# A change to a kernel

A Trainium2 kernel in Tile for eight cores. Each change is traced through the code before it is run; then its result is given, and at the end why.

## The inputs

From the reference program:

~~~python
D_MODEL = 2048
BATCH = 1
SEQ = 512
DEPTH = 1
EPS = 1e-6
GM_HEADS = 8
GM_HEAD_DIM = 128
GM_W = GM_HEADS * GM_HEAD_DIM
GM_CHUNK = 128
ML_HEADS = 4
ML_QK_DIM = 128
ML_V_DIM = 256
ML_QK_W = ML_HEADS * ML_QK_DIM
ML_W = ML_HEADS * ML_V_DIM
ML_CHUNK = 128
ML_CONV = 4
MIX_W = GM_W + ML_W
SPLITS = [GM_W, GM_W, ML_QK_W, ML_QK_W, ML_W, ML_W, ML_HEADS, ML_HEADS]
PROJ_W = sum(SPLITS)
PEER_HEADS = 8
PEER_QDIM = 128
PEER_HALF = PEER_QDIM // 2
N_KEYS = 128
N_EXPERTS = N_KEYS * N_KEYS
PEER_TOPK = 16
PEER_TOKENS = 128
kernel_name = "hymba_gmlp_mlstm_peer_layer"
_drawn_inputs = setup_float32
def setup_float32(seed: int = 0) -> dict:
    key = jax.random.key(0)
    ks = jax.random.split(key, 24)
    f32 = jnp.float32
    nrm = lambda k, shp, s: jax.random.normal(k, shp, f32) * s
    gain = lambda k, n: 1.0 + 0.02 * jax.random.normal(k, (n,), f32)
    tri = jnp.tril(jnp.ones((GM_CHUNK, GM_CHUNK), f32))
    return {
        "x": jax.random.normal(ks[0], (BATCH, SEQ, D_MODEL), f32),
        "norm1_g": gain(ks[1], D_MODEL),
        "w_in": nrm(ks[2], (D_MODEL, PROJ_W), D_MODEL ** -0.5),
        "gm_vnorm_g": gain(ks[3], GM_W),
        "w_spatial": nrm(ks[4], (GM_HEADS, GM_CHUNK, GM_CHUNK), 0.5 * GM_CHUNK ** -0.5) * tri,
        "b_spatial": 1.0 + 0.01 * jax.random.normal(ks[5], (GM_HEADS, GM_CHUNK), f32),
        "ml_conv_w": nrm(ks[6], (ML_CONV, 2 * ML_QK_W), ML_CONV ** -0.5),
        "ml_conv_b": nrm(ks[7], (2 * ML_QK_W,), 0.01),
        "ml_b_i": nrm(ks[8], (ML_HEADS,), 0.1),
        "ml_b_f": jnp.linspace(3.0, 6.0, ML_HEADS, dtype=f32) + nrm(ks[9], (ML_HEADS,), 0.1),
        "gm_out_g": gain(ks[10], GM_W),
        "ml_out_g": gain(ks[11], ML_W),
        "w_out": nrm(ks[12], (MIX_W, D_MODEL), MIX_W ** -0.5),
        "norm2_g": gain(ks[13], D_MODEL),
        "peer_wq": nrm(ks[14], (D_MODEL, PEER_HEADS * PEER_QDIM), D_MODEL ** -0.5),
        "peer_k1": nrm(ks[15], (PEER_HEADS, N_KEYS, PEER_HALF), PEER_HALF ** -0.5),
        "peer_k2": nrm(ks[16], (PEER_HEADS, N_KEYS, PEER_HALF), PEER_HALF ** -0.5),
        "peer_u": nrm(ks[17], (N_EXPERTS, D_MODEL), D_MODEL ** -0.5),
        "peer_v": nrm(ks[18], (N_EXPERTS, D_MODEL), (PEER_HEADS * PEER_TOPK) ** -0.5),
        "final_g": gain(ks[19], D_MODEL),
    }
def setup_float32(seed=0):
    import zlib
    import numpy as np
    out = dict(_drawn_inputs(seed))
    spreads = {}
    factors = {'gm_vnorm_g': 64.0,
     'b_spatial': 64.0,
     'ml_conv_b': 8.0,
     'ml_b_i': 64.0,
     'gm_out_g': 19.48,
     'ml_out_g': 18.525,
     'norm2_g': 32.398,
     'final_g': 8.401}
    for name, (base, spread) in spreads.items():
        noise = np.random.default_rng([zlib.crc32(name.encode()), seed]).standard_normal(out[name].shape)
        drawn = base * np.exp(spread * noise) if base else spread * noise
        out[name] = __import__('jax').numpy.asarray(drawn.astype(out[name].dtype))
    for name, factor in factors.items():
        out[name] = (out[name] * factor).astype(out[name].dtype)
    return out
def setup_inputs():
    return {k: jnp.asarray(v).astype(jnp.bfloat16) for k, v in setup_float32(0).items()}
~~~

## The kernel

This version passes the check below.

~~~python
import numpy as np
import concourse.bass as bass
from concourse import mybir
from concourse.kernels.custom_comms.mesh import tile_mesh_allgather_device, tile_mesh_alltoall_device, tile_mesh_einops_device
BF = mybir.dt.bfloat16
F32 = mybir.dt.float32
U16 = mybir.dt.uint16
AF = mybir.ActivationFunctionType
AL = mybir.AluOpType
AX = mybir.AxisListType
GROUPS = [list(range(8))]
ALL = ("core_a", "core_b", "hbm")
EPS = 1e-6
def input_shard_spec():
    return {
        "peer_u": (ALL, None),
        "peer_v": (ALL, None),
        "peer_wq": (None, ALL),
        "peer_k1": (ALL, None, None),
        "peer_k2": (ALL, None, None),
        "w_out": (None, ALL),
        "norm2_g": (ALL,),
        "w_spatial": (ALL, None, None),
        "b_spatial": (ALL, None),
        "gm_vnorm_g": (ALL,),
        "gm_out_g": (ALL,),
        "ml_out_g": (ALL,),
    }
def kernel(tc, ins, outs):
    nc = tc.nc
    pid = nc.partition_id()
    hid = pid // 2
    qcol = (pid % 2) * 512 + hid * 128
    x = ins["x"][0]
    out = outs[0][0]
    w_in = ins["w_in"]
    selh_np = np.zeros((8, 4, 128), np.float32)
    for c in range(8):
        selh_np[c, c // 2, :] = 1.0
    selh_d = nc.inline_tensor(selh_np, name="selh_tab")
    sel_np = np.zeros((128, 2, 32), np.float32)
    for p in range(128):
        sel_np[p, 0, p % 16] = 1.0
        sel_np[p, 1, 16 + p % 16] = 1.0
    sel_d = nc.inline_tensor(sel_np.reshape(128, 64), name="sel_tab")
    s2_np = np.zeros((128, 128), np.float32)
    for p in range(128):
        for m in range(128):
            s2_np[p, m] = 1.0 if p % 16 == m % 16 else 0.0
    s2_d = nc.inline_tensor(s2_np, name="s2_tab")
    def ag(dst, src):
        tile_mesh_allgather_device(tc, dst, src, "R p f -> S p R f", replica_groups=GROUPS)
    def bc(cc, n, dst, src, pat="R p f -> S p R f", sizes=None):
        inc = cc.remote_dma_broadcast_einops(dst, src, remote_sem=cc.sems[n], repeat=pat, sizes=sizes)
        return lambda: cc.wait_inc(cc.sems[n], inc, acquire=[dst])
    import contextlib
    with contextlib.ExitStack() as es:
        cst = es.enter_context(tc.sbuf_pool(name="cst", bufs=1))
        ps = es.enter_context(tc.psum_pool(name="ps", bufs=8))
        wkr = es.enter_context(tc.sbuf_pool(name="wkr", bufs=4))
        ring = es.enter_context(tc.sbuf_pool(name="ring", bufs=25))
        bigp = es.enter_context(tc.sbuf_pool(name="bigp", bufs=2))
        es.enter_context(tc.manual_schedule())
        def rt(shape, dt, name):
            return ring.tile(shape, dt, name=name, tag="ring")
        def ut(name):
            return rt([128, 2048], BF, name)
        def pt(shape, dt, name):
            return ps.tile(shape, dt, name=name, tag="ps")
        pha = contextlib.ExitStack()
        pa = pha.enter_context(tc.sbuf_pool(name="pa", bufs=1))
        wk = pha.enter_context(tc.sbuf_pool(name="wka", bufs=1))
        ident = cst.tile([128, 128], BF, name="ident")
        identf = cst.tile([128, 128], F32, name="identf")
        onesf = cst.tile([128, 128], F32, name="onesf")
        nc.vector.memset(onesf[:], 1.0)
        nc.gpsimd.affine_select(identf[:], onesf[:], [[-1, 128]], compare_op=AL.is_equal, fill=0.0, base=0, channel_multiplier=1)
        nc.vector.tensor_copy(ident[:], identf[:])
        onesb = pa.tile([128, 128], BF, name="onesb")
        nc.vector.memset(onesb[:], 1.0)
        warm = pa.tile([128, 512], BF, name="warm")
        nc.vector.memset(warm[:], 0.0)
        epsa = cst.tile([128, 1], F32, name="epsa")
        nc.vector.memset(epsa[:], EPS)
        mhalf = cst.tile([128, 4], F32, name="mhalf")
        nc.vector.memset(mhalf[:], -0.5)
        ecst = cst.tile([128, 16], F32, name="ecst")
        nc.vector.memset(ecst[:], float(np.e))
        small = pa.tile([32, 128], BF, name="small")
        nc.vector.memset(small[:], 0.0)
        g1r = pa.tile([16, 128], BF, name="g1r")
        nc.scalar.dma_start(g1r[:], ins["norm1_g"][:].rearrange("(k p) -> k p", p=128))
        bif = pa.tile([4, 2], BF, name="bif")
        nc.scalar.dma_start(bif[:, 0:1], ins["ml_b_i"][:].unsqueeze(1))
        nc.scalar.dma_start(bif[:, 1:2], ins["ml_b_f"][:].unsqueeze(1))
        nc.scalar.dma_start(small[0:1, :], ins["gm_out_g"][:].unsqueeze(0))
        nc.scalar.dma_start(small[1:2, :], ins["ml_out_g"][:].unsqueeze(0))
        nc.scalar.dma_start(small[4:5, :], ins["b_spatial"][:, :])
        xs = [ut(f"xs{i}") for i in range(4)]
        wmv = pa.tile([128, 16, 136], BF, name="wmv")
        wgv = rt([128, 16, 128], BF, "wgv")
        wqk = rt([128, 16, 128], BF, "wqk")
        wu = rt([128, 16, 128], BF, "wu")
        wo = rt([128, 16, 128], BF, "wo")
        wout = pa.tile([128, 16, 256], BF, name="wout")
        xres = pa.tile([128, 4, 256], BF, name="xres")
        def wload(dst, col):
            nc.sync.dma_start(dst, w_in[:, bass.ds(col, 128)].rearrange("(k p) c -> p k c", p=128))
        for i in range(4):
            nc.sync.dma_start(xs[i][:], x[i * 128:(i + 1) * 128, :])
            if i == 1:
                wload(wmv[:, :, 0:128], pid * 128 + 3072)
                nc.sync.dma_start(wmv[:, :, 128:136], w_in[:, 5120:5128].rearrange("(k p) c -> p k c", p=128))
        wload(wqk[:], qcol + 2048)
        wload(wo[:], pid * 128 + 4096)
        wload(wgv[:], pid * 128 + 1024)
        wload(wu[:], pid * 128)
        cw = ins["ml_conv_w"]
        nc.gpsimd.dma_start(small[8:12, :], cw[:, bass.ds(qcol, 128)])
        cb = ins["ml_conv_b"][:].unsqueeze(0)
        nc.gpsimd.dma_start(small[12:13, :], cb[:, bass.ds(qcol, 128)])
        nc.gpsimd.dma_start(small[2:4, :], ins["norm2_g"][:].rearrange("(p a) -> a p", a=2))
        selh = pa.tile([4, 128], F32, name="selh")
        nc.gpsimd.dma_start(selh[:], selh_d[bass.ds(pid, 1)].rearrange("a b c -> (a b) c"))
        wsp = pa.tile([128, 128], BF, name="wsp")
        nc.gpsimd.dma_start(wsp[:], ins["w_spatial"][0])
        gvbc = pa.tile([128, 128], BF, name="gvbc")
        nc.gpsimd.dma_start(gvbc[:], ins["gm_vnorm_g"][:].unsqueeze(0).to_broadcast([128, 128]))
        kk12 = pa.tile([128, 128], BF, name="kk12")
        nc.gpsimd.dma_start(kk12[:, 0:64], ins["peer_k1"][0])
        nc.gpsimd.dma_start(kk12[:, 64:128], ins["peer_k2"][0])
        iota128 = cst.tile([128, 128], BF, name="iota128")
        nc.gpsimd.iota(iota128[:], [[1, 128]], base=0, channel_multiplier=0, allow_small_or_imprecise_dtypes=True)
        def rsq(dst, src, scale, eps, n=4):
            t = wkr.tile([128, n], F32, name="rsq_t")
            nc.vector.tensor_scalar(t[:], src, scale, eps, op0=AL.mult, op1=AL.add)
            nc.gpsimd.tensor_tensor(dst, t[:], mhalf[:, 0:n], op=AL.pow)
        def rsq_act(dst, src, scale, bias):
            t = wkr.tile([128, 4], F32, name="rsqa_t")
            nc.scalar.activation(t[:], src, AF.Ln, scale=scale, bias=bias)
            nc.scalar.activation(dst, t[:], AF.Exp, scale=-0.5)
        uT = []
        un = {}
        def after(d, ins):
            tc.add_manual_dep(d.ins, ins.ins.name, mybir.DependencyInfo(mybir.DependencyClass.Sync, mybir.DependencyReason.DATA), reason="bulk load behind an exchange")
        def load_un(e, gate=None):
            un[e] = ut("un")
            d = nc.sync.dma_start(un[e][:], ins["peer_u"][e * 128:(e + 1) * 128, :])
            if gate is not None:
                after(d, gate)
        pend = []
        fst = [0]
        def fpe(n):
            for _ in range(n):
                e, hh = fst[0] // 2, fst[0] % 2
                if e > 15:
                    return
                fst[0] += 1
                if hh == 0:
                    uT.append(rt([128, 16, 128], BF, "uTe"))
                p = pt([128, 8, 128], BF, "ptu")
                for k in range(8):
                    nc.tensor.transpose(p[:, k, :], un[e][:].rearrange("p (r c a) -> p r a c", r=8, a=2)[:, (hh * 8 + k) // 2, k % 2], ident[:])
                pend.append((uT[e], hh, p))
        def fev(engs):
            for c in engs:
                if pend:
                    t, hh, p = pend.pop(0)
                    (nc.vector.tensor_copy if c == "v" else nc.scalar.copy)(t[:, hh * 8:hh * 8 + 8, :], p[:])
        def fill(engs):
            for c in engs:
                fpe(1)
                fev(c)
        nc.scalar.preload_act_table_set("natural_log_exp_and_others")
        p = pt([128, 512], F32, "pwarm")
        for _ in range(10):
            nc.tensor.matmul(p[:], warm[:, 0:128], warm[:], start=True, stop=True)
        g1T = pa.tile([128, 16], F32, name="g1T")
        p = pt([128, 16], BF, "pg1")
        nc.tensor.transpose(p[:], g1r[:], ident[0:16, 0:16])
        nc.vector.tensor_copy(g1T[:], p[:])
        xT = [rt([128, 4, 512], BF, f"xT{i}") for i in range(4)]
        ss1 = pa.tile([128, 4], F32, name="ss1")
        r1 = pa.tile([128, 4], F32, name="r1")
        junk = rt([128, 2048], BF, "junk")
        sst = pa.tile([128, 8], F32, name="sst")
        def proj(i, w, n, name, extra=()):
            p = pt([128, n], F32, name)
            for k in range(16):
                nc.tensor.matmul(p[:], xT[k // 4][:, k % 4, i * 128:(i + 1) * 128], w[:, k, :], start=(k == 0), stop=(k == 15))
                if k % 4 == 2 and k // 4 < len(extra):
                    extra[k // 4]()
            return p
        def sqs(i):
            nc.scalar.activation(junk[:], xs[i][:], AF.Square, accum_out=ss1[:, i:i + 1])
        def xtr(P):
            for m in range(4):
                p = pt([128, 4, 256], BF, "ptx")
                for ii in range(2):
                    for k in range(4):
                        nc.tensor.transpose(p[:, k, ii * 128:(ii + 1) * 128], xs[2 * P + ii][:, (4 * m + k) * 128:(4 * m + k + 1) * 128], ident[:])
                for k in range(4):
                    dst = xT[m][:, k, P * 256:(P + 1) * 256]
                    sc1 = g1T[:, 4 * m + k:4 * m + k + 1]
                    if m < 3 or P == 0:
                        nc.vector.tensor_scalar(dst, p[:, k, :], sc1, None, op0=AL.mult)
                    else:
                        nc.scalar.activation(dst, p[:, k, :], AF.Copy, scale=sc1)
        sqs(0)
        sqs(1)
        xtr(0)
        pmvs = [proj(i, wmv, 136, "pmv") for i in range(2)]
        sqs(2)
        sqs(3)
        xtr(1)
        rsq(r1[:], ss1[:], 1.0 / 2048, EPS)
        r1h = pa.tile([128, 4], F32, name="r1h")
        nc.vector.tensor_scalar(r1h[:], r1[:], 0.5, None, op0=AL.mult)
        nc.sync.dma_start(wout[:], ins["w_out"][:, :].rearrange("(k p) c -> p k c", p=128))
        nc.sync.dma_start(xres[:], x[:, bass.ds(pid * 256, 256)].rearrange("(i p) c -> p i c", p=128))
        for e in range(2):
            load_un(e)
        rhl = pa.tile([128, 2, 4], BF, name="rhl")
        nc.gpsimd.tensor_copy(rhl[:, 0], r1[:])
        nc.gpsimd.tensor_tensor(rhl[:, 1], r1[:], rhl[:, 0], op=AL.subtract)
        dg = wk.tile([128, 2, 4, 128], BF, name="dg")
        for z in range(2):
            nc.gpsimd.tensor_tensor(dg[:, z], ident[:].unsqueeze(1).to_broadcast([128, 4, 128]), rhl[:, z].unsqueeze(2).to_broadcast([128, 4, 128]), op=AL.mult)
        vml = pa.tile([128, 4, 129], BF, name="vml")
        nc.vector.memset(vml[:, :, 128:129], 1.0)
        gts = pa.tile([128, 4, 8], F32, name="gts")
        for i in range(4):
            p = pmvs[i] if i < 2 else proj(i, wmv, 136, "pmv")
            nc.vector.tensor_scalar(gts[:, i, :], p[:, 128:136], r1[:, i:i + 1], None, op0=AL.mult)
            nc.vector.tensor_scalar(vml[:, i, 0:128], p[:, 0:128], r1[:, i:i + 1], None, op0=AL.mult)
        biff = pa.tile([4, 2], F32, name="biff")
        nc.vector.tensor_copy(biff[:], bif[:])
        gth = pa.tile([128, 2, 4, 8], BF, name="gth")
        nc.vector.tensor_copy(gth[:, 0], gts[:])
        nc.vector.tensor_tensor(gth[:, 1], gts[:], gth[:, 0], op=AL.subtract)
        pq = pt([128, 512], F32, "pqk")
        def qk_mm(k0, k1):
            for k in range(k0, k1):
                nc.tensor.matmul(pq[:], wqk[:, k, :], xT[k // 4][:, k % 4, :], start=(k == 0), stop=(k == 15))
        qk_mm(0, 4)
        pgi = pt([4, 512], F32, "pgi")
        pgf = pt([4, 512], F32, "pgf")
        for dst, c in ((pgf, 4), (pgi, 0)):
            for i in range(4):
                for z in range(2):
                    nc.tensor.matmul(dst[:, i * 128:(i + 1) * 128], gth[:, z, i, c:c + 4], ident[:], start=(z == 0), stop=(z == 1))
        gr1 = rt([4, 2, 512], F32, "gr1")
        gr2 = rt([4, 2, 512], F32, "gr2")
        gr3 = rt([4, 2, 512], F32, "gr3")
        g_ab, g_mf, gF, gB, gA, gM = [g[:, z] for g in (gr1, gr2, gr3) for z in range(2)]
        nc.scalar.activation(g_ab, pgf[:], AF.Abs, bias=biff[:, 1:2])
        nc.scalar.activation(g_ab, g_ab, AF.Exp, scale=-1.0)
        nc.scalar.activation(g_ab, g_ab, AF.Ln, bias=1.0)
        nc.scalar.preload_act_table_set("exp_and_others")
        nc.vector.tensor_scalar(g_mf, pgf[:], biff[:, 1:2], 0.0, op0=AL.add, op1=AL.min)
        smT = pa.tile([128, 32], F32, name="smT")
        psm = pt([128, 32], BF, "psm")
        nc.tensor.transpose(psm[:, 0:13], small[0:13, :], ident[0:13, 0:13])
        nc.vector.tensor_copy(smT[:, 0:13], psm[:, 0:13])
        pR = pt([128, 512], F32, "pR")
        for z in range(2):
            nc.tensor.matmul(pR[:], onesb[:], dg[:, z].rearrange("p a b -> p (a b)"), start=(z == 0), stop=(z == 1))
        Rbc = pa.tile([128, 512], F32, name="Rbc")
        nc.scalar.copy(Rbc[:], pR[:])
        qk_mm(4, 16)
        nc.vector.tensor_tensor_scan(gB, g_mf, g_ab, 0.0, op0=AL.add, op1=AL.subtract)
        nc.vector.scalar_tensor_tensor(gA, pgi[:], biff[:, 0:1], gB, op0=AL.add, op1=AL.subtract)
        nc.vector.tensor_tensor_scan(gM, gA, gA, 0.0, op0=AL.max, op1=AL.max)
        nc.gpsimd.tensor_tensor(gF, gB, gM, op=AL.add)
        nc.gpsimd.tensor_scalar(gF, gF, -1.0, 26.0, op0=AL.mult, op1=AL.min)
        wsm = pa.tile([128, 128], BF, name="wsm")
        nc.gpsimd.affine_select(wsm[:], wsp[:], [[-1, 128]], compare_op=AL.is_ge, fill=0.0, base=0, channel_multiplier=1)
        gMs = rt([4, 2, 512], BF, "gMs")
        nc.scalar.copy(gMs[:, 0], gM)
        selhb = pa.tile([4, 128], BF, name="selhb")
        nc.vector.tensor_copy(selhb[:], selh[:])
        raw = wk.tile([128, 515], F32, name="raw")
        nc.vector.memset(raw[:, 0:3], 0.0)
        nc.vector.tensor_tensor(raw[:, 3:515], pq[:], Rbc[:], op=AL.mult)
        cvth = rt([128, 2, 512], F32, "cvth")
        nc.scalar.activation(cvth[:, 0], raw[:, 0:512], AF.Identity, scale=smT[:, 8:9], bias=smT[:, 12:13])
        nc.vector.tensor_tensor(gMs[:, 1], gM, gMs[:, 0], op=AL.subtract)
        for t in range(1, 4):
            nc.vector.scalar_tensor_tensor(cvth[:, 0], raw[:, t:t + 512], smT[:, 8 + t:9 + t], cvth[:, 0], op0=AL.mult, op1=AL.add)
        qkl = pa.tile([128, 512], BF, name="qkl")
        qkT = pa.tile([128, 2, 512], BF, name="qkT")
        sst_all = pa.tile([128, 8, 8], F32, name="sst_all")
        qk_all = bigp.tile([128, 8, 512], BF, name="qk_all", tag="big")
        ybig = bigp.tile([128, 2, 8, 512], BF, name="ybig", tag="big")
        cc1 = contextlib.ExitStack()
        cc = cc1.enter_context(tc.collective(replica_groups=GROUPS, shared_outs=[qk_all[:], sst_all[:], ybig[:]], sems=4))
        og = pa.tile([128, 4, 128], F32, name="og")
        def o_mm(i, extra=()):
            p = proj(i, wo, 128, "ppo", extra)
            nc.scalar.activation(og[:, i, :], p[:], AF.Tanh, scale=r1h[:, i:i + 1])
        o_mm(0)
        o_mm(1)
        nc.scalar.activation(gF, gF, AF.Exp)
        nc.scalar.activation(cvth[:, 1], cvth[:, 0], AF.Tanh, scale=0.5)
        pM = pt([128, 512], F32, "pM")
        for z in range(2):
            nc.tensor.matmul(pM[:], selhb[:], gMs[:, z], start=(z == 0), stop=(z == 1))
        pc = pt([128, 8], F32, "pc")
        def pcol(n, g, i):
            return lambda: nc.tensor.matmul(pc[:, n:n + 1], g[:, i * 128:(i + 1) * 128], selh[:, 0:1], start=True, stop=True)
        o_mm(2, [pcol(i, gA, i) for i in range(4)])
        o_mm(3)
        acol = pa.tile([128, 8], F32, name="acol")
        Wt = []
        def decay_w(j):
            n = 512 - 128 * j
            w_j = pa.tile([128, n], F32, name=f"W{j}")
            nc.vector.tensor_scalar(w_j[:], pM[:, 128 * j:512], acol[:, j:j + 1], 0.0, op0=AL.subtract, op1=AL.max)
            Wt.append(w_j)
        nc.vector.scalar_tensor_tensor(qkl[:], cvth[:, 1], 1.0, cvth[:, 0], op0=AL.add, op1=AL.mult)
        wait_qk = bc(cc, 3, qk_all[:], qkl[:])
        nc.vector.tensor_copy(acol[:, 0:4], pc[:, 0:4])
        for j in range(4):
            decay_w(j)
        for j in range(4):
            nc.scalar.activation(Wt[j][:], Wt[j][:], AF.Exp, scale=-1.0)
            nc.gpsimd.affine_select(Wt[j][:, 0:128], Wt[j][:, 0:128], [[1, 128]], compare_op=AL.is_ge, fill=0.0, base=0, channel_multiplier=-1)
        nc.scalar.preload_act_table_set("gelu_apprx_tanh_and_others")
        pws = pt([128, 2, 128], BF, "pws")
        nc.tensor.transpose(pws[:, 0], wsm[:], ident[:])
        nc.tensor.transpose(pws[:, 1], kk12[:], ident[:])
        wsT = pa.tile([128, 128], BF, name="wsT")
        kT12 = cst.tile([128, 128], BF, name="kT12")
        gv = pa.tile([128, 4, 128], F32, name="gv")
        gvg = pa.tile([128, 4, 128], F32, name="gvg")
        nml = pa.tile([128, 4, 128], F32, name="nml")
        Dc = pa.tile([128, 4], F32, name="Dc")
        Sb = []
        def sqa(y, i, dst):
            sq = wk.tile([128, 128], F32, name="sq", bufs=2)
            nc.scalar.activation(sq[:], y[:, i, :], AF.Square, accum_out=dst)
        def gv_mm(i):
            p = proj(i, wgv, 128, "pgv")
            nc.scalar.activation(gv[:, i, :], p[:], AF.Gelu_apprx_tanh, scale=r1[:, i:i + 1])
            jk = wk.tile([128, 128], F32, name="jk")
            nc.scalar.activation(jk[:], gv[:, i, :], AF.Square, accum_out=sst[:, i:i + 1])
            nc.gpsimd.tensor_tensor(gvg[:, i, :], gv[:, i, :], gvbc[:], op=AL.mult)
        for i in range(4):
            gv_mm(i)
        nc.scalar.copy(wsT[:], pws[:, 0])
        nc.scalar.copy(kT12[:], pws[:, 1])
        ug = pa.tile([128, 4, 128], F32, name="ug")
        def u_mm(i, extra=()):
            p = proj(i, wu, 128, "ppu", extra)
            nc.scalar.activation(ug[:, i, :], p[:], AF.Gelu_apprx_tanh, scale=r1[:, i:i + 1])
        wait_qk()
        qk_i = nc.vector.tensor_copy(qkT[:], qk_all[:, bass.ds(hid * 2, 2), :])
        for e in range(2, 5):
            load_un(e, qk_i)
        for j in range(4):
            n = 512 - 128 * j
            p = pt([128, n], F32, "pS")
            nc.tensor.matmul(p[:], qkT[:, 1, 128 * j:128 * j + 128], qkT[:, 0, 128 * j:512], start=True, stop=True)
            s_j = pa.tile([128, n], BF, name=f"S{j}")
            nc.vector.scalar_tensor_tensor(s_j[:], p[:], 0.25 * 128 ** -0.5, Wt[j][:], op0=AL.mult, op1=AL.mult)
            Sb.append(s_j)
        u_mm(0, [pcol(4 + i, gF, i) for i in range(4)])
        pns = []
        for i in range(4):
            p = pt([128, 129], F32, "pnum")
            for j in range(i + 1):
                nc.tensor.matmul(p[:], Sb[j][:, (i - j) * 128:(i - j + 1) * 128], vml[:, j, :], start=(j == 0), stop=(j == i))
            nc.vector.scalar_tensor_tensor(nml[:, i, :], og[:, i, :], 1.0, p[:, 0:128], op0=AL.add, op1=AL.mult)
            sqa(nml, i, sst[:, 4 + i:5 + i])
            pns.append(p)
        bc(cc, 0, sst_all[:], sst[:])()
        nc.vector.tensor_copy(acol[:, 4:8], pc[:, 4:8])
        for i in range(4):
            p = pns[i]
            nc.vector.scalar_tensor_tensor(Dc[:, i:i + 1], p[:, 128:129], -1.0, acol[:, 4 + i:5 + i], op0=AL.mult, op1=AL.max)
            dc_i = nc.vector.tensor_tensor(Dc[:, i:i + 1], p[:, 128:129], Dc[:, i:i + 1], op=AL.max)
        load_un(5, dc_i)
        u_mm(1)
        u_mm(2)
        u_mm(3)
        nc.scalar.preload_act_table_set("natural_log_exp_and_others")
        fpe(6)
        d2 = pa.tile([128, 4], F32, name="d2")
        nc.vector.scalar_tensor_tensor(d2[:], Dc[:], 4 * EPS * 256, Dc[:], op0=AL.mult, op1=AL.mult)
        sn2 = pa.tile([128, 4], F32, name="sn2")
        rn = pa.tile([128, 4], F32, name="rn")
        nc.vector.tensor_reduce(sn2[:], sst_all[:, bass.ds(hid * 2, 2), 4:8].rearrange("p r i -> p i r"), axis=AX.X, op=AL.add)
        nc.vector.tensor_tensor(sn2[:], sn2[:], d2[:], op=AL.add)
        rsq(rn[:], sn2[:], 1.0 / 256, 0.0)
        rv = pa.tile([128, 4], F32, name="rv")
        sv4 = pa.tile([128, 4], F32, name="sv4")
        sv_red = nc.vector.tensor_reduce(sv4[:], sst_all[:, :, 0:4].rearrange("p r i -> p i r"), axis=AX.X, op=AL.add)
        load_un(6, sv_red)
        load_un(7, sv_red)
        def head_norm(y, rr):
            yn = wk.tile([128, 4, 128], BF, name="yn", bufs=2)
            for i in range(4):
                if i < 2:
                    nc.vector.tensor_scalar(yn[:, i, :], y[:, i, :], rr[:, i:i + 1], None, op0=AL.mult)
                else:
                    nc.scalar.activation(yn[:, i, :], y[:, i, :], AF.Copy, scale=rr[:, i:i + 1])
            return yn
        def head_out(yn, gcol, nm):
            p = pt([128, 4, 128], BF, "pyt")
            for i in range(4):
                nc.tensor.transpose(p[:, i, :], yn[:, i, :], ident[:])
            yt = wk.tile([128, 512], BF, name="yt", bufs=2)
            nc.vector.tensor_scalar(yt[:], p[:].rearrange("p a b -> p (a b)"), gcol, None, op0=AL.mult)
            return bc(cc, 1 + nm, ybig[:, nm], yt[:])
        rsq_act(rv[:], sv4[:], 1.0 / 1024, epsa[:])
        ynm = head_norm(nml, rn)
        gvs = pa.tile([128, 4, 128], BF, name="gvs")
        wait_m = head_out(ynm, smT[:, 1:2], 1)
        nc.vector.tensor_tensor(gvs[:], gvg[:], rv[:].unsqueeze(2).to_broadcast([128, 4, 128]), op=AL.mult)
        fev("aa")
        pmx = pt([128, 4, 128], F32, "pmx")
        nc.tensor.matmul(pmx[:].rearrange("p a b -> p (a b)"), wsT[:], gvs[:].rearrange("p a b -> p (a b)"), start=True, stop=True)
        ygm = pa.tile([128, 4, 128], F32, name="ygm")
        ssg = pa.tile([128, 4], F32, name="ssg")
        rg = pa.tile([128, 4], F32, name="rg")
        for i in range(4):
            gm_i = nc.vector.scalar_tensor_tensor(ygm[:, i, :], pmx[:, i, :], smT[:, 4:5], ug[:, i, :], op0=AL.add, op1=AL.mult)
            sqa(ygm, i, ssg[:, i:i + 1])
        load_un(8, gm_i)
        rsq_act(rg[:], ssg[:], 1.0 / 128, epsa[:])
        fev("vv")
        ygn = head_norm(ygm, rg)
        fpe(4)
        wait_g = head_out(ygn, smT[:, 0:1], 0)
        fev("avav")
        fpe(3)
        fev("vava")
        wait_m()
        wait_g()
        cc1.close()
        x1 = cst.tile([128, 4, 256], F32, name="x1")
        pxs = [pt([128, 256], F32, "px1") for _ in range(4)]
        for i in range(4):
            nc.tensor.matmul(pxs[i][:], ident[:], xres[:, i, :], start=True, stop=False)
        wo_i = []
        for half in (1, 0):
            for i in range(4):
                for k in range(8):
                    d = nc.tensor.matmul(pxs[i][:], ybig[:, half, k, i * 128:(i + 1) * 128], wout[:, half * 8 + k, :], start=False, stop=(half == 0 and k == 7))
                wo_i.append(d)
            if half == 1:
                wq = rt([128, 16, 128], BF, "wq")
                after(nc.sync.dma_start(wq[:].rearrange("p (r a) c -> p r (a c)", a=2), ins["peer_wq"][:, :].rearrange("(r p a) c -> p r (a c)", p=128, a=2)), wo_i[0])
                load_un(9, wo_i[1])
                load_un(10, wo_i[1])
                load_un(11, wo_i[1])
                fill('av')
        ss2 = pa.tile([128, 4], F32, name="ss2")
        ss2_all = pa.tile([128, 8, 4], F32, name="ss2_all")
        h2T = bigp.tile([128, 2, 8, 512], BF, name="h2T", tag="big")
        cc2 = contextlib.ExitStack()
        cc = cc2.enter_context(tc.collective(replica_groups=GROUPS, shared_outs=[ss2_all[:], h2T[:]], sems=3))
        for i in range(4):
            jk = wk.tile([128, 256], F32, name="jk2", bufs=2)
            nc.scalar.activation(jk[:], pxs[i][:], AF.Square, accum_out=ss2[:, i:i + 1])
            nc.vector.tensor_copy(x1[:, i, :], pxs[i][:])
        bc(cc, 0, ss2_all[:], ss2[:])()
        fpe(4)
        s24 = pa.tile([128, 4], F32, name="s24")
        r2 = pa.tile([128, 4], F32, name="r2")
        s2_i = nc.vector.tensor_reduce(s24[:], ss2_all[:].rearrange("p r i -> p i r"), axis=AX.X, op=AL.add)
        load_un(12, s2_i)
        rsq_act(r2[:], s24[:], 1.0 / 2048, epsa[:])
        h2 = pa.tile([128, 4, 256], BF, name="h2")
        for i in range(4):
            if i % 2 == 0:
                nc.vector.tensor_scalar(h2[:, i, :], x1[:, i, :], r2[:, i:i + 1], None, op0=AL.mult)
            else:
                nc.scalar.activation(h2[:, i, :], x1[:, i, :], AF.Copy, scale=r2[:, i:i + 1])
        nc.scalar.preload_act_table_set("gelu_apprx_tanh_and_others")
        h2l = pa.tile([128, 2, 512], BF, name="h2l")
        waits = []
        for a in range(2):
            p = pt([128, 512], BF, "ph2")
            for i in range(4):
                nc.tensor.transpose(p[:, i * 128:(i + 1) * 128], h2[:, i, :].rearrange("p (c a) -> p a c", a=2)[:, a], ident[:])
            nc.vector.tensor_scalar(h2l[:, a, :], p[:], smT[:, 2 + a:3 + a], None, op0=AL.mult)
            waits.append(bc(cc, 1 + a, h2T[:, a], h2l[:, a, :]))
        fev("vava")
        fill("vavavav")
        for w in waits:
            w()
        cc2.close()
        KORD = [2 * r for r in range(8)] + [2 * r + 1 for r in range(8)]
        def h2k(kk):
            return h2T[:, kk % 2, kk // 2, :]
        pq = pt([128, 512], F32, "pqp")
        pu0 = pt([128, 512], F32, "pu0")
        for n, kk in enumerate(KORD):
            nc.tensor.matmul(pq[:], wq[:, kk, :], h2k(kk), start=(n == 0), stop=(n == 15))
            if n % 8 == 7:
                for m in range(n - 7, n + 1):
                    nc.tensor.matmul(pu0[:], uT[0][:, KORD[m], :], h2k(KORD[m]), start=(m == 0), stop=(m == 15))
        qpT = cst.tile([128, 512], BF, name="qpT")
        qp_done = nc.vector.tensor_copy(qpT[:], pq[:])
        sc = cst.tile([128, 2, 4, 128], F32, name="sc")
        def scores():
            for z in range(2):
                p = pt([128, 4, 128], F32, "psc")
                for i in range(4):
                    nc.tensor.matmul(p[:, i, :], qpT[64 * z:64 * z + 64, i * 128:(i + 1) * 128], kT12[64 * z:64 * z + 64, :], start=True, stop=True)
                nc.scalar.copy(sc[:, z], p[:])
        pha.close()
        pb = es.enter_context(tc.sbuf_pool(name="pb", bufs=1))
        wk = es.enter_context(tc.sbuf_pool(name="wkb", bufs=1))
        wk2 = es.enter_context(tc.sbuf_pool(name="wkc", bufs=2))
        for e in range(13, 16):
            load_un(e, qp_done)
        vs = []
        for e in range(16):
            v_e = ut("v_e")
            vs.append(v_e)
            if e < 8:
                d = nc.sync.dma_start(v_e[:], ins["peer_v"][e * 128:(e + 1) * 128, :])
                if e == 0:
                    tc.add_manual_dep(d.ins, qp_done.ins.name, mybir.DependencyInfo(mybir.DependencyClass.Sync, mybir.DependencyReason.DATA), reason="after the exchange")
            if e == 8:
                break
        act = pb.tile([128, 16, 512], BF, name="act")
        iota16 = cst.tile([128, 16], F32, name="iota16")
        nc.vector.tensor_copy(iota16[:], iota128[:, 0:16])
        def u_tile(j):
            p = pt([128, 512], F32, "pu")
            for kk in range(16):
                nc.tensor.matmul(p[:], uT[j][:, kk, :], h2k(kk), start=(kk == 0), stop=(kk == 15))
            nc.scalar.activation(act[:, j, :], p[:], AF.Gelu_apprx_tanh)
        def v_load():
            e = len(vs) - 1
            nc.sync.dma_start(vs[e][:], ins["peer_v"][e * 128:(e + 1) * 128, :])
            if e < 15:
                vs.append(rt([128, 2048], BF, "v_e"))
        NEG = -3.0e38
        def top16(vals, idxs, src, n):
            nc.vector.max(vals[:, 0:8], src)
            nc.vector.max_index(idxs[:, 0:8], vals[:, 0:8], src)
            rep = wk.tile([128, 256], F32, name="rep")
            nc.vector.match_replace(rep[:, 0:n], vals[:, 0:8], src, NEG)
            nc.vector.max(vals[:, 8:16], rep[:, 0:n])
            nc.vector.max_index(idxs[:, 8:16], vals[:, 8:16], rep[:, 0:n])
        Ls = [pb.tile([128, 2, 3, 16], BF, name=f"L{g}") for g in range(2)]
        Lrs = [pb.tile([128, 2, 3, 16], BF, name=f"Lr{g}") for g in range(2)]
        def route(i):
            L = Ls[i // 2][:, i % 2]
            v12 = wk.tile([128, 2, 16], F32, name="v12")
            ix = wk.tile([128, 2, 16], U16, name="ix")
            for z in range(2):
                top16(v12[:, z], ix[:, z], sc[:, z, i, :], 128)
            cand = wk.tile([128, 16, 16], F32, name="cand")
            nc.vector.tensor_tensor(cand[:], v12[:, 0].unsqueeze(2).to_broadcast([128, 16, 16]), v12[:, 1].unsqueeze(1).to_broadcast([128, 16, 16]), op=AL.add)
            sv = wk.tile([128, 16], F32, name="sv")
            pos = wk.tile([128, 16], U16, name="pos")
            top16(sv, pos, cand[:].rearrange("p a b -> p (a b)"), 256)
            sd = wk.tile([128, 16], F32, name="sd")
            nc.vector.tensor_scalar(sd[:], sv[:], sv[:, 0:1], None, op0=AL.subtract)
            ex = wk.tile([128, 16], F32, name="ex")
            nc.gpsimd.tensor_tensor(ex[:], ecst[:], sd[:], op=AL.pow)
            ixf = wk.tile([128, 2, 16], F32, name="ixf")
            nc.vector.tensor_copy(ixf[:], ix[:])
            rr = wk.tile([128, 2, 16], U16, name="rr")
            nc.vector.tensor_scalar(rr[:, 0], pos[:], 4, None, op0=AL.logical_shift_right)
            nc.vector.tensor_scalar(rr[:, 1], pos[:], 15, None, op0=AL.bitwise_and)
            rf = wk.tile([128, 2, 16], F32, name="rf")
            nc.vector.tensor_copy(rf[:], rr[:])
            for z in range(2):
                eq = wk.tile([128, 16, 16], F32, name="eq")
                nc.vector.tensor_tensor(eq[:], rf[:, z].unsqueeze(2).to_broadcast([128, 16, 16]), iota16[:].unsqueeze(1).to_broadcast([128, 16, 16]), op=AL.is_equal)
                nc.vector.tensor_tensor(eq[:], eq[:], ixf[:, z].unsqueeze(1).to_broadcast([128, 16, 16]), op=AL.mult)
                with nc.allow_low_precision(reason="indices below 128 are exact in bfloat16"):
                    nc.vector.tensor_reduce(L[:, z, :], eq[:], axis=AX.X, op=AL.add)
            zs = wk.tile([128, 2], F32, name="zs")
            nc.vector.tensor_reduce(zs[:, 0:1], ex[:], axis=AX.X, op=AL.add)
            nc.vector.reciprocal(zs[:, 1:2], zs[:, 0:1])
            nc.vector.tensor_scalar(L[:, 2, :], ex[:], zs[:, 1:2], None, op0=AL.mult)
        def send_lists(g):
            p = pt([16, 6, 128], BF, "pL")
            for c in range(6):
                nc.tensor.transpose(p[:, c, :], Ls[g][:, c // 3, c % 3, :], ident[:])
            Lt = wk.tile([16, 6, 128], BF, name="Lt")
            nc.scalar.copy(Lt[:], p[:])
            tile_mesh_alltoall_device(tc, Lrs[g][:].rearrange("p i c t -> p (i c) t"), Lt[:], "R k c (S t) -> S (R k) c t", replica_groups=GROUPS)
        ABs = {}
        def onehot(i):
            Lr = Lrs[i // 2][:, i % 2]
            A = wk.tile([128, 16, 128], BF, name="A")
            B = wk.tile([128, 16, 128], BF, name="B")
            nc.vector.tensor_tensor(A[:], iota128[:].unsqueeze(1).to_broadcast([128, 16, 128]), Lr[:, 0].unsqueeze(2).to_broadcast([128, 16, 128]), op=AL.is_equal)
            lf = wk.tile([128, 2, 16], F32, name="lf")
            nc.vector.tensor_copy(lf[:], Lr[:, 1:3])
            for t in range(16):
                nc.vector.tensor_scalar(B[:, t, :], iota128[:], lf[:, 0, t:t + 1], lf[:, 1, t:t + 1], op0=AL.is_equal, op1=AL.mult)
            ABs[i] = (A, B)
        Grs = [pb.tile([128, 8, 16, 16], BF, name=f"Gr{i}") for i in range(4)]
        def gmm(i):
            A, B = ABs[i]
            Gs = wk.tile([128, 8, 16, 16], BF, name="Gs")
            for q in range(4):
                p = pt([128, 4, 128], F32, "pG")
                for t in range(4):
                    nc.tensor.matmul(p[:, t, :], B[:, 4 * q + t, :], A[:, 4 * q + t, :], start=True, stop=True)
                nc.scalar.copy(Gs[:, :, :, 4 * q:4 * q + 4].rearrange("p s j t -> p t (s j)"), p[:])
            tile_mesh_alltoall_device(tc, Grs[i][:].rearrange("p r j t -> p r (j t)"), Gs[:].rearrange("p s j t -> p s (j t)"), replica_groups=GROUPS)
        def GA(i, j0, j1):
            a = act[:, j0:j1, i * 128:(i + 1) * 128].rearrange("p j (r t) -> p j r t", r=8)
            nc.vector.tensor_tensor(a, a, Grs[i][:, :, j0:j1, :].rearrange("p r j t -> p j r t"), op=AL.mult)
        nc.scalar.activation(act[:, 0, :], pu0[:], AF.Gelu_apprx_tanh)
        scores()
        route(0)
        route(1)
        for j in range(1, 6):
            u_tile(j)
            if j >= 3:
                fill('avav')
        send_lists(0)
        xo = pb.tile([128, 4, 256], F32, name="xo")
        tile_mesh_alltoall_device(tc, xo[:].rearrange("p i n -> p (i n)"), x1[:].rearrange("p i n -> p (i n)"), "R (S t) d -> S (R t) d", replica_groups=GROUPS)
        route(2)
        for j in range(6, 10):
            u_tile(j)
            v_load()
        onehot(0)
        gmm(0)
        route(3)
        onehot(1)
        for j in range(10, 12):
            u_tile(j)
            v_load()
        send_lists(1)
        u_tile(12)
        v_load()
        gmm(1)
        for j in range(13, 15):
            u_tile(j)
        v_load()
        onehot(2)
        GA(0, 0, 8)
        u_tile(15)
        nc.scalar.preload_act_table_set("natural_log_exp_and_others")
        gmm(2)
        GA(0, 8, 16)
        sel = cst.tile([128, 2, 32], BF, name="sel")
        selff = cst.tile([128, 64], F32, name="selff")
        nc.scalar.dma_start(selff[:], sel_d[:, :])
        s2m = cst.tile([128, 128], F32, name="s2m")
        nc.scalar.dma_start(s2m[:], s2_d[:, :])
        fgt = pb.tile([128, 256], BF, name="fgt")
        for q in range(8):
            nc.scalar.dma_start(fgt[16 * q:16 * q + 16, :], ins["final_g"][256 * q:256 * q + 256].unsqueeze(0).to_broadcast([16, 256]))
        onehot(3)
        nc.vector.tensor_copy(sel[:].rearrange("p a m -> p (a m)"), selff[:])
        vbig = bigp.tile([128, 4, 2048], BF, name="vbig", tag="big")
        ysbs = {}
        rvbs = {}
        pfs = {}
        def v_part(i, q):
            if q == 0:
                ysbs[i] = vbig[:, i % 2]
            if i == 3 and q == 3:
                for z in range(2):
                    c = 1536 + 256 * z
                    p = pt([128, 256], F32, "pvl")
                    for j in range(16):
                        nc.tensor.matmul(p[:], act[:, j, i * 128:(i + 1) * 128], vs[j][:, c:c + 256], start=(j == 0), stop=(j == 15))
                    nc.vector.tensor_copy(ysbs[i][:, c:c + 256], p[:])
                return
            p = pt([128, 512], F32, "pv")
            for j in range(16):
                nc.tensor.matmul(p[:], act[:, j, i * 128:(i + 1) * 128], vs[j][:, q * 512:(q + 1) * 512], start=(j == 0), stop=(j == 15))
            if q % 2 == 0:
                nc.vector.tensor_copy(ysbs[i][:, q * 512:(q + 1) * 512], p[:])
            else:
                nc.scalar.copy(ysbs[i][:, q * 512:(q + 1) * 512], p[:])
        def v_send(i, q0, q1):
            if i not in rvbs:
                rvbs[i] = vbig[:, 2 + i % 2]
            sl = slice(512 * q0, 512 * q1)
            if i < 3:
                tile_mesh_alltoall_device(tc, rvbs[i].rearrange("p (r n) -> p r n", r=8), ysbs[i], "R (S t) (c n) -> S (c t) R n", {"c": 8}, replica_groups=GROUPS)
            else:
                tile_mesh_alltoall_device(tc, rvbs[i][:, sl], ysbs[i][:, sl], "R (S t) d -> S (R t) d", replica_groups=GROUPS)
        def v_sum(i):
            yr = wk2.tile([128, 256], F32, name="yr")
            nc.vector.tensor_reduce(yr[:], rvbs[i].rearrange("p (r n) -> p n r", r=8), axis=AX.X, op=AL.add)
            nc.vector.tensor_tensor(yr[:], yr[:], xo[:, i, :], op=AL.add)
            pfs[i] = yr
        def v_red(i, q0, q1):
            if i not in pfs:
                pfs[i] = pt([128, 256], F32, "pf")
                nc.tensor.matmul(pfs[i][:], identf[:], xo[:, i, :], start=True, stop=False)
            for q in range(q0, q1):
                for z in range(2):
                    nc.tensor.matmul(pfs[i][32 * q:32 * q + 32, :], sel[:, z, :], rvbs[i][:, 512 * q + 256 * z:512 * q + 256 * z + 256], start=False, stop=(z == 1), tile_position=(0, 32 * q))
        fin = {}
        epst = cst.tile([128, 1], F32, name="epst")
        nc.vector.memset(epst[:], EPS)
        def final_a(i):
            jk = wk2.tile([128, 256], F32, name="jk3")
            ssf = wk2.tile([128, 1], F32, name="ssf")
            nc.scalar.activation(jk[:], pfs[i][:], AF.Square, accum_out=ssf[:])
            yf = wk2.tile([128, 256], F32, name="yf")
            nc.vector.tensor_tensor(yf[:], pfs[i][:], fgt[:], op=AL.mult)
            fin[i] = (yf, ssf)
        def final_b(i):
            yf, ssf = fin[i]
            p = pt([128, 1], F32, "pss")
            nc.tensor.matmul(p[:], s2m[:], ssf[:], start=True, stop=True)
            rf_ = wk2.tile([128, 2], F32, name="rfin")
            nc.scalar.activation(rf_[:, 0:1], p[:], AF.Ln, scale=1.0 / 2048, bias=epst[:])
            nc.scalar.activation(rf_[:, 1:2], rf_[:, 0:1], AF.Exp, scale=-0.5)
            of = wk2.tile([128, 256], BF, name="of")
            nc.vector.tensor_scalar(of[:], yf[:], rf_[:, 1:2], None, op0=AL.mult)
            oall = obig[:, i]
            pat = "R (a t) n -> S (R t) (a n)"
            if i < 3:
                tile_mesh_allgather_device(tc, oall, of[:], pat, {"t": 16}, replica_groups=GROUPS)
            else:
                bc(cl, 1, oall, of[:], pat, {"t": 16})()
                cl3.close()
            nc.sync.dma_start(out[128 * i:128 * i + 64, :], oall[0:64, :])
            nc.scalar.dma_start(out[128 * i + 64:128 * i + 128, :], oall[64:128, :])
        obig = bigp.tile([128, 4, 2048], BF, name="obig", tag="big")
        for i in range(4):
            for q in range(4):
                if q == 3 and i < 3:
                    GA(i + 1, 0, 8)
                    GA(i + 1, 8, 16)
                v_part(i, q)
                if i == 0 and q == 0:
                    gmm(3)
                if i > 0 and q == (0 if i == 3 else 1):
                    v_sum(i - 1)
                    final_a(i - 1)
                if i > 0 and q == (1 if i == 3 else 2):
                    final_b(i - 1)
                if i == 3 and q == 2:
                    v_send(3, 0, 3)
            if i < 3:
                v_send(i, 0, 4)
            else:
                cl3 = contextlib.ExitStack()
                cl = cl3.enter_context(tc.collective(replica_groups=GROUPS, shared_outs=[rvbs[3][:, 1536:], obig[:, 3]], sems=2))
                inc = cl.remote_dma_broadcast_einops(rvbs[3][:, 1536:], ysbs[3][:, 1536:], remote_sem=cl.sems[0], rearrange="R (S t) d -> S (R t) d")
                cl.wait_inc(cl.sems[0], inc, acquire=[rvbs[3][:, 1536:]])
        v_red(3, 0, 3)
        v_red(3, 3, 4)
        final_a(3)
        final_b(3)
~~~

## The check

Each version is built for the chip and then run in the instruction-level simulator with its race detector on. The run must end, and the outputs must be finite and agree with the reference within bounds. A version can fail by a data race, a semaphore race, a deadlock, NaN or inf, wrong values, a read of memory that it has not written, or a refusal by the build. The simulator fills memory that was never written with NaN and refuses most reads of bytes that still belong to an earlier tile. Tile gives a tile its slot at its first write; tiles of one tag take their slots in the order in which the code first writes them, while other ready work may be reordered; a deadlock over slots is found when the kernel is built.

## Change 1, to the kernel above

~~~diff
--- before.py
+++ after.py
@@ -148,12 +148,26 @@
             d = nc.sync.dma_start(un[e][:], ins["peer_u"][e * 128:(e + 1) * 128, :])
             if gate is not None:
                 after(d, gate)
+        def load_ub(e, gate):
+            un[e] = ut("unb")
+            v = un[e][:].rearrange("p (eb r i) -> p eb r i", eb=4, r=8)
+            for A in range(4):
+                for eb in range(4):
+                    r0 = e * 128 + 32 * eb
+                    d = nc.sync.dma_start(v[32 * A:32 * A + 32, eb], ins["peer_u"][r0:r0 + 32, :].rearrange("j (r A i) -> A j r i", A=4, i=64)[A])
+                    if A == 0 and eb == 0:
+                        after(d, gate)
+        def tr_ub(e):
+            t = rt([128, 16, 128], BF, "uTe")
+            uT.append(t)
+            for a in range(2):
+                nc.vector.transpose(t[:].rearrange("p (r a) (eb j) -> p a eb r j", a=2, eb=4)[:, a], un[e][:].rearrange("p (eb r i a) -> p a eb r i", eb=4, r=8, a=2)[:, a])
         pend = []
         fst = [0]
         def fpe(n):
             for _ in range(n):
                 e, hh = fst[0] // 2, fst[0] % 2
-                if e > 15:
+                if e > 12:
                     return
                 fst[0] += 1
                 if hh == 0:
@@ -488,6 +502,8 @@
             waits.append(bc(cc, 1 + a, h2T[:, a], h2l[:, a, :]))
         fev("vava")
         fill("vavavav")
+        fev("a")
+        assert not pend
         for w in waits:
             w()
         cc2.close()
@@ -514,8 +530,7 @@
         pb = es.enter_context(tc.sbuf_pool(name="pb", bufs=1))
         wk = es.enter_context(tc.sbuf_pool(name="wkb", bufs=1))
         wk2 = es.enter_context(tc.sbuf_pool(name="wkc", bufs=2))
-        for e in range(13, 16):
-            load_un(e, qp_done)
+        load_ub(13, qp_done)
         vs = []
         for e in range(16):
             v_e = ut("v_e")
@@ -593,12 +608,13 @@
             Lr = Lrs[i // 2][:, i % 2]
             A = wk.tile([128, 16, 128], BF, name="A")
             B = wk.tile([128, 16, 128], BF, name="B")
-            nc.vector.tensor_tensor(A[:], iota128[:].unsqueeze(1).to_broadcast([128, 16, 128]), Lr[:, 0].unsqueeze(2).to_broadcast([128, 16, 128]), op=AL.is_equal)
+            first = nc.vector.tensor_tensor(A[:], iota128[:].unsqueeze(1).to_broadcast([128, 16, 128]), Lr[:, 0].unsqueeze(2).to_broadcast([128, 16, 128]), op=AL.is_equal)
             lf = wk.tile([128, 2, 16], F32, name="lf")
             nc.vector.tensor_copy(lf[:], Lr[:, 1:3])
             for t in range(16):
                 nc.vector.tensor_scalar(B[:, t, :], iota128[:], lf[:, 0, t:t + 1], lf[:, 1, t:t + 1], op0=AL.is_equal, op1=AL.mult)
             ABs[i] = (A, B)
+            return first
         Grs = [pb.tile([128, 8, 16, 16], BF, name=f"Gr{i}") for i in range(4)]
         def gmm(i):
             A, B = ABs[i]
@@ -618,8 +634,6 @@
         route(1)
         for j in range(1, 6):
             u_tile(j)
-            if j >= 3:
-                fill('avav')
         send_lists(0)
         xo = pb.tile([128, 4, 256], F32, name="xo")
         tile_mesh_alltoall_device(tc, xo[:].rearrange("p i n -> p (i n)"), x1[:].rearrange("p i n -> p (i n)"), "R (S t) d -> S (R t) d", replica_groups=GROUPS)
@@ -627,7 +641,10 @@
         for j in range(6, 10):
             u_tile(j)
             v_load()
-        onehot(0)
+        tr_ub(13)
+        oh_i = onehot(0)
+        load_ub(14, oh_i)
+        load_ub(15, oh_i)
         gmm(0)
         route(3)
         onehot(1)
@@ -635,6 +652,8 @@
             u_tile(j)
             v_load()
         send_lists(1)
+        tr_ub(14)
+        tr_ub(15)
         u_tile(12)
         v_load()
         gmm(1)
~~~

### Trace

1. Hunks in order.
   - New `load_ub`: a ring tile `unb` [128, 2048] bf16, sixteen `nc.sync` DMAs, the first gated.
   - New `tr_ub`: a ring tile `uTe`, two VectorE block transposes, and an append to `uT`.
   - `fpe` stops at e > 12 instead of 15.
   - `fev("a")` and an assert come before the cc2 waits.
   - `load_un(13..15)` becomes `load_ub(13, qp_done)`.
   - `onehot` returns its first instruction.
   - The `fill('avav')` for j = 3..5 goes away.
   - `tr_ub(13)` and the loads of 14 and 15 stand around `onehot(0)`.
   - `tr_ub(14)` and `tr_ub(15)` stand after `send_lists(1)`.

2. Does `assert not pend` hold? Halves issued by `fpe`: 6, 4, 3, then 2 from `fill('av')`, 4, and 7 from `fill("vavavav")`, which makes 26. That is exactly e = 0..12, two halves each, so the new bound drops nothing. Evacuations: `aa` 2, `vv` 2, `avav` 4, `vava` 4, fill 2, `vava` 4, fill 7, giving 25. No `fev` runs dry on the way: the pending counts are 6, 4, 2, 6, 2, 5, 1, 1, 5, 1, 1. The added `fev("a")` is the 26th, `pend` is empty, and the second half of uT[12] is written before `u_tile(12)`. Without that line it would have lacked a writer once the j-loop fills were removed.

3. Which writes went with the removed fills? Their 12 calls transposed e = 13..15 and evacuated the leftover half. The leftover is covered by step 2. Tiles 13..15 must come from `tr_ub`. The list has 13 entries, and the calls append 13, 14, 15 in that order. `tr_ub(13)` precedes `u_tile(13)`; `tr_ub(14)` and `tr_ub(15)` precede `u_tile(12)`. Every `uT[j]` read therefore has an earlier writer under its own index.

4. Shapes in `load_ub`. The destination view is (eb 4, r 8, i 64) = 2048. `v[32*A:32*A+32, eb]` is [32, 8, 64]. The source is 32 rows of 2048 = 8 × 4 × 64, reordered to A j r i and indexed at A, giving [32, 8, 64]. Partition stepping is only in dim 0 and the last dim is contiguous at 128 bytes. Last trip: e = 15, eb = 3 gives r0 = 2016 and rows 2016..2047 of the 2048-row shard, in bounds. The trips A = 0..3, eb = 0..3 cover 4 × 32 partitions and 4 × 512 columns, so all bytes are written before VectorE reads them. Each DMA makes 256 short runs, far below 65,535 descriptors per engine.

5. Does the data land where the matmul expects it? After the load, un[32A+j, eb, r, q] = U[128e+32eb+j, 256r+64A+q]. `tr_ub` views q as 2i+a. Input and output views are both [128, 4, 8, 32]. The Trainium skill's VectorE page describes the transpose as independently transposed 32×32 blocks, each staying in its place. Hence uT[32A+i, 2r+a, 32eb+j] = U[128e+32eb+j, 256r+64A+2i+a]. The PE path gives uT[c, 2r+a, j'] = U[128e+j', 256r+2c+a]. With c = 32A+i, 2c = 64A+2i, and with j' = 32eb+j, the two agree. Samples: A=0, eb=0, i=j=0, r=a=0 gives column 0; A=2, i=5, r=3, a=1 gives 768+128+10+1 = 907, and c = 69 gives 768+138+1 = 907; the last is A=3, i=31, r=7, a=1: 1792+192+62+1 = 2047.

6. Is the transpose operand legal? Both operands are bf16 in SBUF, 128 partitions, one input, so no quadrant pair arises. Input free steps are eb 512, r 64, i 2 elements; output steps are eb 32, r 256, j 1. That is three free dims per side, with counts divisible by 32 in the innermost. All starts are 2-byte aligned. Whether the builder takes a stepped innermost dim for this instruction is not stated by the Trainium skill; nothing printed refuses it. This stays as the residual risk.

7. Ring slots, 25 in all, in first-write order after the exchange: un13, v0..v7, v8..v11, uT13, un14, un15, v12, v13, uT14, uT15, v14, v15.
   - At v7: uT0 is done with `pu0`, so uT1..12 (12), un13 and 8 v tiles make 21; `wq` ended with the `pq` matmuls.
   - At v11, after `u_tile(9)`: uT10..12, un13, v0..11 make 16.
   - uT13 makes 17, then un13 is released; un14 and un15 make 18.
   - At v13, after `u_tile(11)`: uT12, uT13, un14, un15, v0..13 make 18.
   - uT14 and uT15 make 20, then 18.
   - v14 follows `u_tile(12)`: uT13..15 plus 15 make 18. v15 follows `u_tile(14)`: uT15 plus 16 make 17.
   The count never passes 21 in the changed part, so no first write needs a slot freed by a later instruction.

8. Can the queues wait in a circle? The sync queue meets un13 (gate `qp_done`, earlier on VectorE), v0..v11, then un14 behind `oh_i`. `oh_i` is the first instruction of `onehot(0)`, needing the lists sent by `send_lists(0)` and, ahead of it on VectorE, `tr_ub(13)`. That one needs only un13, already ahead on the queue. `oh_i` needs nothing issued after un14. Next v12 and v13 follow. `tr_ub(14)` sits on VectorE after `route(3)` and `onehot(1)` and waits for un14, gated by an earlier VectorE instruction. PE's `u_tile(13)` to `u_tile(15)` wait for those transposes only. All edges point backwards in code.

9. Only the first of sixteen DMAs carries the gate: can the other fifteen write a slot still in use? The manual edge is a timing choice (`reason="bulk load behind an exchange"`). The slot's reuse is ordered by Tile's own release tracking, and the fifteen follow the gated one on the same in-order issuing queue. Fifteen disjoint regions written by concurrent DMAs do not overlap. VectorE reads the whole tile, so Tile draws an edge from each writer; completion order between the DMAs is not relied upon.

10. PSUM: the `ptu` banks for e = 13..15 vanish, and the leftover one is released sooner by an ACT copy, which sits in every activation table set. The `ps` tag only loses demand. `onehot`'s return value has `.ins`, like the other tensor_tensor results handed to `after`. SBUF pools are unchanged in size.

11. Forecast: the data mapping, slot counts and waits all close. The riskiest new access is the VectorE read of `un[e]` in `tr_ub`, filled by sixteen DMAs; the loops over `A` and `eb` fill all of it and Tile orders the read behind each. The remaining doubt is a builder rule on the strided block transpose. The version should pass.

Verdict before the run: it passes the check (chance of passing: 82 in 100).

### Result

The version passed the check.

## Why change 1 passed

A near version read memory that it had not written, or went out of bounds:

~~~text
concourse.bass_interp.WorkerFailure: Worker process crashed during simulation: 1 (exit code 1), 2 (exit code 1), 3 (exit code 1), 4 (exit code 1), 5 (exit code 1), 6 (exit code 1), 7 (exit code 1), 8 (exit code 1)
Worker 1 raised RuntimeError: Attempt to read data for sbuf tensor uTe_1289 (id: 149) accessed memory that's potentially conflicting with
- un_360 (line 65, id: 45)
(The other workers' errors are in this exception's `raised`, and on stderr.)
~~~

From that version to this one:

~~~diff
--- before.py
+++ after.py
@@ -503,4 +503,6 @@
         fev("vava")
         fill("vavavav")
+        fev("a")
+        assert not pend
         for w in waits:
             w()
~~~

The easiest break is the last transposed half before the waits on the second exchange. The `fpe` calls up to there issue 6 + 4 + 3 + 2 + 4 + 7 = 26 halves, which are tiles 0 to 12. The `fev` letters, before the added line, evacuate 2 + 2 + 4 + 4 + 2 + 4 + 7 = 25. The added `fev("a")` takes the 26th, so half `hh = 1` of `uT[12]` is written before `u_tile(12)` reads `uT[j][:, kk, :]`, and `assert not pend` checks it at build time. In the kernel before the change, `fill('avav')` in the loop over j emptied `pend`; this change removes it.

The near version differs by those two lines alone. Its read of `uTe_1289` met bytes still belonging to `un_360`: a `uTe` tile had taken a ring slot that a `un` tile held before, and part of it was never written. The message does not give the tile's index; by the count above, `uT[12]` is the only `uTe` tile left with an unwritten half. The rule, from the check's description, is that most reads of bytes that still belong to an earlier tile are refused.

The replaced tiles 13 to 15 hold up too: `load_ub` fills all of `un[e]`, and `tr_ub` maps column 256r + 64A + 2i + a to the place where the tensor-engine path puts it.

The trace in hindsight. The forecast was right. Step 2 decided it: it counted 26 issued against 25 evacuated and named the missing writer, which the near version's run bears out. Step 8 is false in two places. "wait for those transposes only": `u_tile(13)` reads what `tr_ub(13)` wrote, not 14 or 15, and each `u_tile` also reads `h2T` and needs a PSUM slot of tag `ps`. "needs only un13": `tr_ub(13)` also first-writes a ring tile `uTe`; by the code-order count of step 7, 17 of the 25 slots are then live, so the conclusion stands. The pass settles the doubt of step 6 about the stepped innermost dimension for the builder and the simulator; no run on a chip is shown.

To carry over. When a change removes calls that drain a pending list and bounds the producer, recount issued against drained items up to the first reader, and check that the last item still has a writer there.
